# A change to a kernel

A Trainium2 kernel in Tile for eight cores. Each change is traced through the code before it is run; then its result is given, and at the end why.

## The inputs

From the reference program:

~~~python
D_MODEL = 1024
BATCH = 1
SEQ = 1024
DEPTH = 2
GRID_W = 64
HEAD_DIM = 64
BLOCK = 128
A_HEADS = 8
A_KV = 2
B_HEADS = 8
B_KV = 2
WINDOW = 128
C_HEADS = 16
NA_ROWS = 8
NA_COLS = 16
MEM_LEN = 256
M_HEADS = 4
M_HEAD_DIM = 128
MEM_W = M_HEADS * M_HEAD_DIM
REL_BUCKETS = 32
REL_MAX_DIST = 128
ROPE_THETA = 10000.0
EPS = 1e-6
MIX_EVEN = A_HEADS * HEAD_DIM + B_HEADS * HEAD_DIM + MEM_W
MIX_ODD = C_HEADS * HEAD_DIM + MEM_W
SPLIT_EVEN = [A_HEADS * HEAD_DIM, A_KV * HEAD_DIM, A_KV * HEAD_DIM,
              B_HEADS * HEAD_DIM, B_KV * HEAD_DIM, B_KV * HEAD_DIM,
              MEM_W, MIX_EVEN]
SPLIT_ODD = [C_HEADS * HEAD_DIM, C_HEADS * HEAD_DIM, C_HEADS * HEAD_DIM,
             MEM_W, MIX_ODD]
IN_EVEN = sum(SPLIT_EVEN)
IN_ODD = sum(SPLIT_ODD)
N_EVEN = (DEPTH + 1) // 2
N_ODD = DEPTH // 2
kernel_name = "hybrid_grid_encoder_block"
_drawn_inputs = setup_float32
def setup_float32(seed: int = 0) -> dict:
    key = jax.random.key(0)
    ks = jax.random.split(key, 16)
    f32 = jnp.float32
    nrm = lambda k, shp: jax.random.normal(k, shp, dtype=f32)
    return {
        "x": nrm(ks[0], (BATCH, SEQ, D_MODEL)),
        "mem": nrm(ks[1], (BATCH, MEM_LEN, D_MODEL)),
        "norm_gain": 1.0 + 0.05 * nrm(ks[2], (DEPTH, D_MODEL)),
        "mem_norm_gain": 1.0 + 0.05 * nrm(ks[3], (D_MODEL,)),
        "w_in_even": nrm(ks[4], (N_EVEN, D_MODEL, IN_EVEN)) * D_MODEL ** -0.5,
        "w_out_even": nrm(ks[5], (N_EVEN, MIX_EVEN, D_MODEL)) * MIX_EVEN ** -0.5,
        "q_norm_a": 1.0 + 0.05 * nrm(ks[6], (N_EVEN, HEAD_DIM)),
        "k_norm_a": 1.0 + 0.05 * nrm(ks[7], (N_EVEN, HEAD_DIM)),
        "sink_b": 0.5 * nrm(ks[8], (N_EVEN, B_HEADS)),
        "rel_bias": 0.5 * nrm(ks[9], (REL_BUCKETS, B_HEADS)),
        "w_in_odd": nrm(ks[10], (N_ODD, D_MODEL, IN_ODD)) * D_MODEL ** -0.5,
        "w_out_odd": nrm(ks[11], (N_ODD, MIX_ODD, D_MODEL)) * MIX_ODD ** -0.5,
        "rpb_c": 0.5 * nrm(ks[12], (N_ODD, C_HEADS, 2 * NA_ROWS - 1, 2 * NA_COLS - 1)),
        "w_mem_kv": nrm(ks[13], (DEPTH, D_MODEL, 2 * MEM_W)) * D_MODEL ** -0.5,
        "final_norm_gain": 1.0 + 0.05 * nrm(ks[14], (D_MODEL,)),
    }
def setup_float32(seed=0):
    import zlib
    import numpy as np
    out = dict(_drawn_inputs(seed))
    spreads = {}
    factors = {'norm_gain': 5.645,
     'mem_norm_gain': 8.0,
     'q_norm_a': 8.0,
     'k_norm_a': 8.0,
     'sink_b': 8.0,
     'rel_bias': 3.356}
    for name, (base, spread) in spreads.items():
        noise = np.random.default_rng([zlib.crc32(name.encode()), seed]).standard_normal(out[name].shape)
        drawn = base * np.exp(spread * noise) if base else spread * noise
        out[name] = __import__('jax').numpy.asarray(drawn.astype(out[name].dtype))
    for name, factor in factors.items():
        out[name] = (out[name] * factor).astype(out[name].dtype)
    return out
def setup_inputs():
    return {k: jnp.asarray(v).astype(jnp.bfloat16) for k, v in setup_float32(0).items()}
~~~

## The kernel

This version passes the check below. Parts that the changes do not touch are left out, as marked.

~~~python
import numpy as np
from concourse import bass, mybir
BF = mybir.dt.bfloat16
F16 = mybir.dt.float16
F32 = mybir.dt.float32
AF = mybir.ActivationFunctionType
ALU = mybir.AluOpType
AX = mybir.AxisListType
EPS = 1e-6
NEG = -1.0e9
GROUPS = [list(range(8))]
def input_shard_spec():
# ... lines 13 to 39 left out
def _c_mask():
    m = np.zeros((128, 2, 12, 3, 32), np.float32)
    for half in range(2):
        for ty, (strip, c0) in enumerate(((3, 32), (1, 8), (0, 0))):
            for r in range(8):
                for c in range(16):
                    row, col = half * 8 + r, strip * 16 + c
                    rs, cs = min(max(row - 4, 0), 8), min(max(col - 8, 0), 48)
                    kr = half * 4 + np.arange(12)
                    kc = c0 + np.arange(32)
                    ok = ((kr >= rs) & (kr < rs + 8))[:, None] & ((kc >= cs) & (kc < cs + 16))[None]
                    m[127 - (r * 16 + c), half, :, ty] = np.where(ok, 0.0, NEG)
    return m.reshape(128, 2304)
def kernel(tc, ins, outs):
    import ml_dtypes
    nc = tc.nc
    out = outs[0]
    bf = lambda a: np.ascontiguousarray(a).astype(ml_dtypes.bfloat16)
    d_rope = nc.inline_tensor(_rope_table(), name="rope_tab")
    d_oh = nc.inline_tensor(bf(_bucket_onehot()), name="bucket_oh")
    d_cm = nc.inline_tensor(bf(_c_mask()), name="c_mask")
    d_flip = nc.inline_tensor(bf(np.eye(128, dtype=np.float32)[::-1]), name="flip")
    d_id = nc.inline_tensor(np.eye(128, dtype=np.float16), name="ident")
    edge = np.zeros((8, 128, 2), np.float32)
    edge[0, :, 0] = NEG
    edge[7, :, 1] = NEG
    d_edge = nc.inline_tensor(edge.reshape(1024, 2), name="edge_tab")
    pid = nc.partition_id()
    from contextlib import ExitStack
    with ExitStack() as st:
# ... lines 70 to 82 stand in the diff
        def W(shape, dt, name, bufs=None, tag=None):
# ... lines 84 to 94 stand in the diff
            for b in held:
                after(d, b)
            return d
        def after(d, b):
            tc.add_manual_dep(
                d.ins, b.ins.name,
                mybir.DependencyInfo(mybir.DependencyClass.Sync, mybir.DependencyReason.DATA),
                reason="this load gives way to an exchange",
            )
        we = ins["w_in_even"][0].rearrange("(k p) n -> p k n", p=128)
        wo_ = ins["w_in_odd"][0].rearrange("(k p) n -> p k n", p=128)
        xt = T([128, 1024], BF, "xt")
        ld(out=xt[:], in_=ins["x"][0])
        gains = T([1, 4, 1024], BF, "gains")
        ld(out=gains[:, 0:2, :], in_=ins["norm_gain"][:, :].rearrange("(o a) d -> o a d", o=1))
        ident = T([128, 128], F16, "ident")
        ld(out=ident[:], in_=d_id[:])
        wkv = T([128, 8, 512], BF, "wkv")
        ld(out=wkv[:, :, 0:256], in_=we[:, :, 512:768])
        rope = T([128, 128], F32, "rope")
        ld(out=rope[:], in_=d_rope[bass.ds(pid * 128, 128), :])
        gqk = T([128, 2, 64], BF, "gqk")
        ld(out=gqk[:, 1, :], in_=ins["k_norm_a"][0].partition_broadcast(128))
        ld(out=wkv[:, :, 256:512], in_=we[:, :, 1280:1536])
        ld(out=gqk[:, 0, :], in_=ins["q_norm_a"][0].partition_broadcast(128))
        ld(out=gains[:, 2, :], in_=ins["mem_norm_gain"][:].rearrange("(o d) -> o d", o=1))
        ld(out=gains[:, 3, :], in_=ins["final_norm_gain"][:].rearrange("(o d) -> o d", o=1))
        wqa = T([128, 8, 512], BF, "wqa")
        ld(out=wqa[:], in_=we[:, :, 0:512])
        memt = T([128, 2, 1024], BF, "memt")
        ld(out=memt[:], in_=ins["mem"][0].rearrange("(j p) d -> p j d", p=128))
        relb = T([33, 8], BF, "relb")
        nc.vector.memset(relb[32:33, :], 1.0)
        ld(out=relb[0:32, :], in_=ins["rel_bias"][:, :])
        ohb = T([33, 512], BF, "ohb")
        ld(out=ohb[:], in_=d_oh[:])
        wm = T([128, 2, 8, 128], BF, "wm")
        for l in range(2):
            ld(out=wm[:, l], in_=ins["w_mem_kv"][l].rearrange("(k p) n -> p k n", p=128))
        wqb = T([128, 8, 512], BF, "wqb")
        wqm = [T([128, 8, 512], BF, "wqm0")]
        edg = T([128, 2], F32, "edg")
        sinkb = T([128, 8], BF, "sinkb")
        flip = T([128, 128], BF, "flip")
        wg0 = T([128, 3, 8, 512], BF, "wg0")
        wout = [T([128, 12, 1024], BF, "wout0")]
        def load_wg(i):
            ld(out=wg0[:, i], in_=we[:, :, 2048 + 512 * i : 2560 + 512 * i])
        def load_wout(l, order=(0, 1, 2)):
            src = ins["w_out_even" if l == 0 else "w_out_odd"][0].rearrange("(k p) n -> p k n", p=128)
            for i in order:
                ld(out=wout[l][:, 4 * i : 4 * i + 4, :], in_=src[:, 4 * i : 4 * i + 4, :])
        ones = T([1, 128], BF, "ones")
# ... lines 148 to 150 left out
        gb = [T([128, 1024], BF, f"gb{i}") for i in range(4)]
        def bcast_gain(i):
            for n in range(2):
                ps = accp()
                nc.tensor.matmul(ps[:], lhsT=ones[:], rhs=gains[:, i, 512 * n : 512 * n + 512], start=True, stop=True)
                if i == 0:
                    nc.vector.tensor_copy(gb[i][:, 512 * n : 512 * n + 512], ps[:])
                else:
                    nc.scalar.copy(gb[i][:, 512 * n : 512 * n + 512], ps[:])
        cgq, cgk = T([128, 2, 64], F32, "cgq"), T([128, 2, 64], F32, "cgk")
        for dst, gi, sc in ((cgk, 1, 8.0), (cgq, 0, 1.0)):
            nc.vector.scalar_tensor_tensor(
                out=dst[:, 0, :], in0=rope[:, 0:64], scalar=sc, in1=gqk[:, gi, :], op0=ALU.mult, op1=ALU.mult
            )
            for a in range(2):
                v = lambda ap: ap.rearrange("p (h a i) -> p h a i", h=2, a=2)
                nc.vector.scalar_tensor_tensor(
# ... lines 168 to 171 left out
                    op0=ALU.mult,
# ... lines 173 to 179 left out
        def norm_rows(src, gain, dst):
            ss = W([128, 1], F32, "nss")
            junk = W([128, 1024], BF, "njunk", bufs=1)
            nc.scalar.activation(junk[:], src, AF.Square, accum_out=ss[:])
            r = rsqrt_sum(ss[:], 1024, 1)
            for n in range(2):
                c = slice(512 * n, 512 * n + 512)
                nc.vector.scalar_tensor_tensor(
                    out=dst[:, c], in0=src[:, c], scalar=r[:], in1=gain[:, c], op0=ALU.mult, op1=ALU.mult
                )
# ... lines 190 to 203 left out
        def transpose8(src, dst):
            pt = tps()
            for n in range(2):
                for k in range(4 * n, 4 * n + 4):
                    nc.tensor.transpose(pt[:, 128 * k : 128 * k + 128], src[:, 128 * k : 128 * k + 128], ident[:])
                v = pt[:, 512 * n : 512 * n + 512].rearrange("p (k t) -> p k t", k=4)
                (nc.vector.tensor_copy if n == 0 else nc.scalar.copy)(dst[:, 4 * n : 4 * n + 4], v)
        def proj(hT, w):
            ps = accp()
            for k in range(8):
                nc.tensor.matmul(ps[:], lhsT=hT[:, k, :], rhs=w[:, k, :], start=(k == 0), stop=(k == 7))
            return ps
        bcast_gain(0)
        h0 = T([128, 1024], F16, "h0")
        norm_rows(xt[:], gb[0][:], h0[:])
        warm = T([128, 512], BF, "warm")
        nc.gpsimd.memset(warm[:], 0.0)
        pw = accp()
        for i in range(7):
            nc.tensor.matmul(pw[:], lhsT=warm[:, 0:128], rhs=warm[:], start=True, stop=True)
        hT0 = T([128, 8, 128], F16, "hT0")
        transpose8(h0, hT0[:])
        def rope_of(ps, nh, cg, add):
            t1 = W([128, nh, 64], F32, f"t1{nh}", bufs=1)
            t2 = W([128, nh, 64], F32, f"t2{nh}", bufs=1)
            nc.vector.tensor_tensor(
                t1[:], ps.rearrange("p (h d) -> p h d", h=nh), cg[:, 0, :].unsqueeze(1).to_broadcast([128, nh, 64]),
                op=ALU.mult,
            )
            cv = cg[:, 1, :].rearrange("p (f a i) -> p f a i", f=2, a=2)
            for a in range(2):
                nc.vector.tensor_tensor(
                    t2[:].rearrange("p h (f a i) -> p h f a i", f=2, a=2)[:, :, :, a, :],
                    ps.rearrange("p (h f a i) -> p h f a i", h=nh, f=2, a=2)[:, :, :, 1 - a, :],
                    cv[:, :, a, :].unsqueeze(1).to_broadcast([128, nh, 2, 16]),
                    op=ALU.mult,
                )
            add(t1[:], t1[:], t2[:], op=ALU.add)
            return t1
        pay = T([128, 512], F16, "pay")
        kk = T([128, 256], F16, "kk")
        pka = accp()
        for k in range(8):
            nc.tensor.matmul(pka[:, 0:128], lhsT=hT0[:, k, :], rhs=wkv[:, k, 0:128], start=(k == 0), stop=(k == 7))
        sq2 = W([128, 128], F32, "sq2", bufs=1)
        ss2 = W([128, 2], F32, "ss2", bufs=1)
        for h in range(2):
            c = slice(64 * h, 64 * h + 64)
            nc.scalar.activation(sq2[:, c], pka[:, c], AF.Square, accum_out=ss2[:, h : h + 1])
        r = rsqrt_sum(ss2[:], 64, 2)
        t = rope_of(pka[:, 0:128], 2, cgk, nc.vector.tensor_tensor)
        nc.vector.tensor_tensor(
            kk[:, 0:128].rearrange("p (h d) -> p h d", h=2), t[:], r[:].unsqueeze(2).to_broadcast([128, 2, 64]),
            op=ALU.mult,
        )
        ps = accp()
        for k in range(8):
            nc.tensor.matmul(ps[:, 0:384], lhsT=hT0[:, k, :], rhs=wkv[:, k, 128:512], start=(k == 0), stop=(k == 7))
        nc.scalar.copy(kk[:, 128:256], ps[:, 128:256])
        nc.scalar.mul(pay[:, 128:256], ps[:, 0:128], 0.5)
        nc.scalar.mul(pay[:, 384:512], ps[:, 256:384], 0.5)
        pt = tps()
        for j in (1, 0):
            nc.tensor.transpose(pt[:, 128 * j : 128 * j + 128], kk[:, 128 * j : 128 * j + 128], ident[:])
        nc.vector.tensor_copy(
            pay[:].rearrange("p (a b c) -> p a b c", a=2, b=2)[:, :, 0, :], pt[:, 0:256].rearrange("p (a c) -> p a c", a=2)
        )
        every = T([128, 10, 512], F16, "every")
        nc.gpsimd.memset(every[:, 0, 256:512], 0.0)
        nc.gpsimd.memset(every[:, 9, 256:512], 0.0)
        with tc.collective(replica_groups=GROUPS, shared_outs=[every[:, 1:9, :]], sems=1) as cc:
            (recv,) = cc.sems
            inc = cc.remote_dma_broadcast_einops(every[:, 1:9, :], pay[:], remote_sem=recv, repeat="R p f -> S p R f")
            cc.wait_inc(recv, 16, acquire=[every[:, 1:9, :]])
        def headpair_view(t):
            return t[:].rearrange("p (t g d) -> p g t d", t=4, g=2)
        def transpose4(src, dst):
            pt = tps()
            for j in range(4):
                nc.tensor.transpose(pt[:, 128 * j : 128 * j + 128], src[:, 128 * j : 128 * j + 128], ident[:])
            nc.vector.tensor_copy(dst, pt[:, 0:512].rearrange("p (t q) -> p t q", t=4))
        ps = proj(hT0, wqa)
# ... lines 286 to 323 stand in the diff
            nc.vector.scalar_tensor_tensor(out=dst, in0=th[:], scalar=1.0, in1=ps, op0=ALU.add, op1=ALU.mult)
# ... lines 325 to 367 stand in the diff
        ld(out=tdr[:].rearrange("h r c -> (h r) c"), in_=tz[:])
        wgm1 = T([128, 8, 512], BF, "wgm1")
        wqm.append(T([128, 8, 512], BF, "wqm1"))
        ld(out=wqm[1][:], in_=wo_[:, :, 3072:3584])
        ld(out=tdr[:, 4:19, 16:47], in_=ins["rpb_c"][0, bass.ds(pid * 2, 2), :, :])
        ld(out=wgm1[:], in_=wo_[:, :, 4608:5120])
        edr = dr.tile([2, 16, 23, 3, 32], BF, name="edr")
        for h in range(2):
            for y in range(3):
                ld(
                    out=edr[h, :, :, y, :],
                    in_=bass.AP(tdr[:].tensor, h * 23 * 64 + 8 * y, [[1, 16], [64, 23], [1, 32]]),
                )
        wqkvg = T([128, 8, 4, 128], BF, "wqkvg")
        def load_qkvg(j):
            ld(out=wqkvg[:, :, j, :], in_=wo_[:, :, bass.ds(pid * 128 + (0, 1024, 2048, 3584)[j], 128)])
        load_qkvg(1)
        load_qkvg(0)
        wout.append(T([128, 12, 1024], BF, "wout1"))
        cmask = T([128, 2304], BF, "cmask")
        biasC = T([128, 2, 2, 12, 3, 32], BF, "biasC")
        def load_biasC():
            ld(out=cmask[:], in_=d_cm[:])
            for h in range(2):
                for half in range(2):
                    ld(
                        out=biasC[:, h, half].rearrange("p a y b -> p (a y b)"),
                        in_=bass.AP(
                            edr[:].tensor, h * 35328 + (0 if half else 384), [[96, 8], [2208, 16], [1, 1152]]
                        ),
                    )
            for h in range(2):
                bc = biasC[:, h].rearrange("p u a y b -> p (u a y b)")
                nc.gpsimd.tensor_tensor(bc, bc, cmask[:], op=ALU.add)
        def evac_on(eng, dst, src):
            if eng == "v":
                nc.vector.tensor_copy(dst, src)
            else:
                nc.scalar.copy(dst, src)
        def transposes(P, n, engs):
            pt = tps()
            for j in range(n):
                nc.tensor.transpose(pt[:, 128 * j : 128 * j + 128], P(j), ident[:])
            PTs = W([128, 1024], F16, "PTs", bufs=3)
            a = 0
            for e, c in engs:
                evac_on(e, PTs[:, a : a + 128 * c], pt[:, a : a + 128 * c])
                a += 128 * c
            return PTs
        def pv(dst, PTs, j0, n, vchunk):
            for j in range(n):
                nc.tensor.matmul(
                    dst, lhsT=PTs[:, 128 * (j0 + j) : 128 * (j0 + j) + 128], rhs=vchunk(j),
                    start=(j == 0), stop=(j == n - 1),
                )
        def recip(dn, n):
            rd = W([128, n], F32, f"rd{n}", bufs=4)
            nc.vector.reciprocal(rd[:], dn)
            return rd
        def gated(dst, acc, rd, gate):
            nc.vector.scalar_tensor_tensor(out=dst, in0=acc, scalar=rd, in1=gate, op0=ALU.mult, op1=ALU.mult)
        def pair_attention(t, L, score, bias, vchunk, engs):
            S = sps()
            Sv = S[:].rearrange("p (g k) -> p g k", g=2)
            for g in range(2):
                q, k = score(g)
                nc.tensor.matmul(Sv[:, g, 0:L], lhsT=q, rhs=k, start=True, stop=False)
            for g in range(2):
                nc.tensor.matmul(Sv[:, g, 0:L], lhsT=flip[:], rhs=bias(g), start=False, stop=True)
            nm = W([128, 2], F32, "nm2", bufs=4)
            nc.vector.tensor_reduce(nm[:], Sv[:, :, 0:L], axis=AX.X, op=ALU.max, negate=True)
            dn = W([128, 2], F32, "dn2", bufs=4)
            P = W([128, 1024], F16, "P", bufs=3)
            for g in range(2):
                nc.scalar.activation(
                    P[:, 512 * g : 512 * g + L], Sv[:, g, 0:L], AF.Exp, bias=nm[:, g : g + 1], scale=1.0,
                    accum_out=dn[:, g : g + 1],
                )
            PTs = transposes(lambda j: P[:, 512 * (j // 3) + 128 * (j % 3) : 512 * (j // 3) + 128 * (j % 3) + 128], 6, engs)
            acc = accp()
            for g in range(2):
# ... lines 449 to 455 stand in the diff
                    nc.tensor.matmul(
                        SS[g][:, 512 * j : 512 * j + 512],
                        lhsT=qaT[64 * g : 64 * g + 64, t, :],
                        rhs=every[64 * g : 64 * g + 64, 1 + 4 * j : 5 + 4 * j, 0:128],
                        start=True,
                        stop=True,
                    )
            for g in range(2):
                h = 4 * g + t
                nm = W([128, 1], F32, "nm", bufs=4)
                nc.vector.tensor_reduce(nm[:], SS[g][:], axis=AX.X, op=ALU.max, negate=True)
                dn = W([128, 1], F32, "dn", bufs=4)
                P = W([128, 1024], F16, "P", bufs=3)
                nc.scalar.activation(P[:], SS[g][:], AF.Exp, bias=nm[:], scale=1.0, accum_out=dn[:])
                PTs = transposes(lambda j: P[:, 128 * j : 128 * j + 128], 8, (("v", 4), ("s", 4)))
                acc = accp()
# ... lines 472 to 493 stand in the diff
            for j in range(2):
                for h in range(4):
                    nc.tensor.transpose(
                        pt[:, 512 * j + 128 * h : 512 * j + 128 * h + 128],
                        mall[:, 4 + h, 256 * l + 128 * j : 256 * l + 128 * j + 128],
                        ident[:],
                    )
            nc.scalar.mul(mvs[l][:].rearrange("p j c -> p (j c)"), pt[:], 0.5)
        def mem_attention(qmT, l, gate, y, yoff):
            S = sps()
            for h in range(4):
                nc.tensor.matmul(
                    S[:, 256 * h : 256 * h + 256], lhsT=qmT[:, h, :], rhs=mall[:, h, 256 * l : 256 * l + 256],
                    start=True, stop=True,
                )
            nm = W([128, 4], F32, "nm4")
            nc.vector.tensor_reduce(nm[:], S[:].rearrange("p (h k) -> p h k", h=4), axis=AX.X, op=ALU.max, negate=True)
            dn = W([128, 4], F32, "dn4")
            P = W([128, 1024], F16, "P", bufs=3)
            for h in range(4):
                nc.scalar.activation(
                    P[:, 256 * h : 256 * h + 256], S[:, 256 * h : 256 * h + 256], AF.Exp, bias=nm[:, h : h + 1],
                    scale=1.0, accum_out=dn[:, h : h + 1],
                )
            PTs = transposes(lambda j: P[:, 128 * j : 128 * j + 128], 8, (("v", 4), ("v", 4)))
            acc = accp()
            for h in range(4):
                pv(acc[:, 128 * h : 128 * h + 128], PTs, 2 * h, 2, lambda j: mvs[l][:, j, 128 * h : 128 * h + 128])
            rd = recip(dn[:], 4)
# ... lines 523 to 544 stand in the diff
        transpose8(h1, hT1[:])
        hall = T([128, 8, 8, 128], F16, "hall")
        with tc.collective(replica_groups=GROUPS, shared_outs=[hall[:]], sems=1) as cc:
            (recv,) = cc.sems
            cc.remote_dma_broadcast_einops(
                hall[:].rearrange("p r k t -> p r (k t)"), hT1[:].rearrange("p k t -> p (k t)"),
                remote_sem=recv, repeat="R p f -> S p R f",
            )
            cc.wait_inc(recv, 16, acquire=[hall[:]])
        qmT1 = mem_queries(hT1, 1)
        gsm = T([128, 512], F16, "gsm")
        ps = proj(hT1, wgm1)
        gate_of(ps[:], gsm[:])
        ym = T([128, 512], F16, "ym")
        mem_attention(qmT1, 1, gsm, ym, 0)
        yTm = T([128, 4, 128], F16, "yTm")
        transpose4(ym, yTm[:])
        load_qkvg(2)
        load_qkvg(3)
        load_biasC()
        qTc = T([128, 2, 4, 128], F16, "qTc")
        kTc = T([128, 1024], F16, "kTc")
        gTc = T([128, 1024], F16, "gTc")
        def projT(j, half):
            ps = accp()
            for k in range(8):
                nc.tensor.matmul(
                    ps[:], lhsT=wqkvg[:, k, j, :], rhs=hall[:, 4 * half : 4 * half + 4, k, :],
                    start=(k == 0), stop=(k == 7),
                )
            return ps
        for half in range(2):
            ps = projT(1, half)
            hold = nc.scalar.copy(kTc[:, 512 * half : 512 * half + 512], ps[:])
        def do_q(half):
# ... lines 580 to 586 stand in the diff
        c0s = (0, 8, 24, 32)
        vs = T([128, 4, 4, 128], F16, "vs")
        vT = T([128, 4, 512], F16, "vT")
        for half in range(2):
            ps = projT(2, half)
            pvw = ps[:].rearrange("p (r c) -> p r c", c=64)
            for s in range(4):
                dst = vT[:, s, 256 * half : 256 * half + 256].rearrange("p (r c) -> p r c", c=32)
                if s % 2:
                    nc.scalar.mul(dst, pvw[:, :, c0s[s] : c0s[s] + 32], 0.5)
                else:
                    nc.vector.tensor_scalar(dst, pvw[:, :, c0s[s] : c0s[s] + 32], 0.5, None, op0=ALU.mult)
        for s2 in range(2):
            pt = tps()
            for j in range(8):
# ... lines 602 to 607 stand in the diff
        held.clear()
# ... lines 609 to 646 stand in the diff
            cc.remote_dma_broadcast_einops(
                yTr[:], yTc[:].rearrange("p (s t) -> p s t", s=8), remote_sem=recv, rearrange="R p S f -> S p R f"
            )
            cc.wait_inc(recv, 16, acquire=[yTr[:]])
        x2 = T([128, 1024], F32, "x2")
        for n in range(2):
            ps = accp()
            for i in range(12):
                k = (8, 9, 10, 11, 0, 1, 2, 3, 4, 5, 6, 7)[i]
                lh = yTm[:, k - 8, :] if k >= 8 else yTr[:, k, :]
                nc.tensor.matmul(
                    ps[:], lhsT=lh, rhs=wout[1][:, k, 512 * n : 512 * n + 512], start=(i == 0), stop=(i == 11)
                )
            nc.vector.tensor_tensor(x2[:, 512 * n : 512 * n + 512], ps[:], x1[:, 512 * n : 512 * n + 512], op=ALU.add)
        ob = T([128, 1024], BF, "ob")
        norm_halves(x2[:], gb[3][:], ob[:])
        oall = T([128, 8, 1024], BF, "oall")
        with tc.collective(replica_groups=GROUPS, shared_outs=[oall[:]], sems=1) as cc:
            (recv,) = cc.sems
            cc.remote_dma_broadcast_einops(oall[:], ob[:], remote_sem=recv, repeat="R p f -> S p R f")
            cc.wait_inc(recv, 16, acquire=[oall[:]])
        nc.sync.dma_start(out=out[0].rearrange("(r p) d -> p r d", p=128), in_=oall[:])
~~~

## The check

Each version is built for the chip and then run in the instruction-level simulator with its race detector on. The run must end, and the outputs must be finite and agree with the reference within bounds. A version can fail by a data race, a semaphore race, a deadlock, NaN or inf, wrong values, a read of memory that it has not written, or a refusal by the build. The simulator fills memory that was never written with NaN and refuses most reads of bytes that still belong to an earlier tile. Tile gives a tile its slot at its first write; tiles of one tag take their slots in the order in which the code first writes them, while other ready work may be reordered; a deadlock over slots is found when the kernel is built.

## Change 1, to the kernel above

~~~diff
--- before.py
+++ after.py
@@ -70,13 +70,12 @@
         cp = st.enter_context(tc.sbuf_pool(name="const", bufs=1))
         wk = st.enter_context(tc.sbuf_pool(name="work", bufs=2))
         pS = st.enter_context(tc.psum_pool(name="pS", bufs=2))
-        pT = st.enter_context(tc.psum_pool(name="pT", bufs=2))
-        pA = st.enter_context(tc.psum_pool(name="pA", bufs=2))
+        pG = st.enter_context(tc.psum_pool(name="pG", bufs=4))
         dr = st.enter_context(tc.tile_pool(name="dram", bufs=1, space=bass.MemoryType.DRAM))
         shared = {
             "wqkvg": "wkv", "wgm1": "wqa", "wqm1": "wqb", "wout1": "wg0", "hall": "wout0", "oall": "wout0",
             "gains": "mall", "x1": "memT", "x2": "memn", "vT": "biasB", "vs": "memt", "qTc": "h0", "kTc": "hT0",
-            "gTc": "xt", "yTc": "h1", "yTr": "hT1", "ob": "h0", "yT0": "cmask",
+            "gTc": "xt", "sbr": "every", "yTc": "h1", "yTr": "hT1", "ob": "h0", "yT0": "cmask",
         }
         def T(shape, dt, name):
             return cp.tile(shape, dt, name=name, tag=shared.get(name, name))
@@ -84,11 +83,11 @@
             kw = {} if bufs is None else {"bufs": bufs}
             return wk.tile(shape, dt, name=name, tag=tag or name, **kw)
         def accp():
-            return pA.tile([128, 512], F32, name="acc", tag="acc")
+            return pG.tile([128, 512], F32, name="acc", tag="G")
         def sps():
             return pS.tile([128, 1024], F32, name="S", tag="S")
         def tps():
-            return pT.tile([128, 1024], F16, name="PT", tag="PT")
+            return pG.tile([128, 1024], F16, name="PT", tag="G")
         held = []
         def ld(**kw):
             d = nc.sync.dma_start(**kw)
@@ -286,38 +285,35 @@
         qa = T([128, 512], F16, "qa")
         sq8 = W([128, 8, 64], F32, "sq8", bufs=1, tag="th")
         nc.scalar.activation(sq8[:].rearrange("p h d -> p (h d)"), ps[:], AF.Square)
-        t = rope_of(ps[:], 8, cgq, nc.gpsimd.tensor_tensor)
         ss8 = W([128, 8], F32, "ss8", bufs=1)
         hold = nc.vector.reduce_sum(ss8[:], sq8[:], axis=AX.X)
         r = rsqrt_sum(ss8[:], 64, 8)
+        t = rope_of(ps[:], 8, cgq, nc.vector.tensor_tensor)
         nc.vector.tensor_tensor(
             headpair_view(qa), t[:].rearrange("p (g t) d -> p g t d", g=2),
             r[:].rearrange("p (g t) -> p g t", g=2).unsqueeze(3).to_broadcast([128, 2, 4, 64]), op=ALU.mult,
         )
         qaT = T([128, 4, 128], F16, "qaT")
         transpose4(qa, qaT[:])
+        gs0 = T([128, 1536], F16, "gs0")
+        ps = accp()
+        nc.tensor.matmul(ps[0:8, :], lhsT=relb[:], rhs=ohb[:], start=True, stop=True)
+        fb = T([8, 512], BF, "fb")
+        nc.vector.tensor_copy(fb[:], ps[0:8, :])
+        fbd = dr.tile([8, 512], BF, name="fbd")
+        biasB = T([128, 8, 385], BF, "biasB")
+        ld(out=fbd[:], in_=fb[:])
         held.append(hold)
         load_wg(0)
         ld(out=wqb[:], in_=we[:, :, 768:1280])
-        held.clear()
-        bcast_gain(2)
-        gs0 = T([128, 1536], F16, "gs0")
-        memn = T([128, 2, 1024], F16, "memn")
-        memT = T([128, 8, 256], F16, "memT")
-        for j in range(2):
-            norm_rows(memt[:, j, :], gb[2][:], memn[:, j, :])
-            transpose8(memn[:, j, :], memT[:, :, 128 * j : 128 * j + 128])
-        mpay = T([128, 512], F16, "mpay")
-        for l in range(2):
-            ps = accp()
-            for k in range(8):
-                nc.tensor.matmul(ps[:, 0:256], lhsT=wm[:, l, k, :], rhs=memT[:, k, :], start=(k == 0), stop=(k == 7))
-            nc.scalar.copy(mpay[:, 256 * l : 256 * l + 256], ps[:, 0:256])
-        mall = T([128, 8, 512], F16, "mall")
-        with tc.collective(replica_groups=GROUPS, shared_outs=[mall[:]], sems=1) as cc:
-            (recv,) = cc.sems
-            cc.remote_dma_broadcast_einops(mall[:], mpay[:], remote_sem=recv, repeat="R p f -> S p R f")
-            cc.wait_inc(recv, 16, acquire=[mall[:]])
+        ld(out=biasB[:, :, 0:384], in_=bass.AP(fbd[:].tensor, 0, [[1, 128], [512, 8], [1, 384]]))
+        ld(out=edg[:], in_=d_edge[bass.ds(pid * 128, 128), :])
+        ld(out=sinkb[:], in_=ins["sink_b"][0].partition_broadcast(128))
+        ld(out=flip[:], in_=d_flip[:])
+        load_wg(2)
+        ld(out=wqm[0][:], in_=we[:, :, 1536:2048])
+        load_wg(1)
+        load_wout(0)
         def gate_of(ps, dst):
             th = W([128, 512], F32, "th", bufs=1)
             nc.scalar.activation(th[:], ps, AF.Tanh, scale=0.5)
@@ -325,43 +321,6 @@
         def gate0(i):
             ps = proj(hT0, wg0[:, i])
             gate_of(ps[:], gs0[:, 512 * i : 512 * i + 512])
-        gate0(0)
-        load_wg(1)
-        ps = accp()
-        nc.tensor.matmul(ps[0:8, :], lhsT=relb[:], rhs=ohb[:], start=True, stop=True)
-        fb = T([8, 512], BF, "fb")
-        nc.vector.tensor_copy(fb[:], ps[0:8, :])
-        fbd = dr.tile([8, 512], BF, name="fbd")
-        ld(out=fbd[:], in_=fb[:])
-        biasB = T([128, 8, 385], BF, "biasB")
-        ld(out=biasB[:, :, 0:384], in_=bass.AP(fbd[:].tensor, 0, [[1, 128], [512, 8], [1, 384]]))
-        ld(out=wqm[0][:], in_=we[:, :, 1536:2048])
-        ld(out=edg[:], in_=d_edge[bass.ds(pid * 128, 128), :])
-        ld(out=flip[:], in_=d_flip[:])
-        ld(out=sinkb[:], in_=ins["sink_b"][0].partition_broadcast(128))
-        load_wg(2)
-        load_wout(0)
-        nc.gpsimd.tensor_copy(biasB[:, :, 384], sinkb[:])
-        nc.vector.tensor_scalar_add(biasB[:, :, 0:128], biasB[:, :, 0:128], edg[:, 0:1])
-        nc.vector.tensor_scalar_add(biasB[:, :, 256:384], biasB[:, :, 256:384], edg[:, 1:2])
-        ps = proj(hT0, wqb)
-        q_ps = ps
-        qb = T([128, 512], F16, "qb")
-        nc.scalar.mul(headpair_view(qb), ps[:].rearrange("p (g t d) -> p g t d", g=2, t=4), 0.125)
-        qbT = T([128, 4, 128], F16, "qbT")
-        transpose4(qb, qbT[:])
-        def mem_queries(hT, l):
-            ps = proj(hT, wqm[l])
-            qm = W([128, 512], F16, "qm")
-            nc.scalar.mul(qm[:], ps[:], 128.0**-0.5)
-            qmT = W([128, 4, 128], F16, "qmT")
-            transpose4(qm, qmT[:])
-            return qmT
-        bcast_gain(1)
-        bcast_gain(3)
-        qmT0 = mem_queries(hT0, 0)
-        gate0(1)
-        gate0(2)
         tz = T([46, 64], BF, "tz")
         nc.gpsimd.memset(tz[:], 0.0)
         tdr = dr.tile([2, 23, 64], BF, name="tdr")
@@ -449,7 +408,7 @@
                 pv(acc[:, 64 * g : 64 * g + 64], PTs, 3 * g, 3, lambda j: vchunk(g, j))
             return acc, recip(dn[:], 2)
         y0 = T([128, 1536], F16, "y0")
-        for t in range(4):
+        def attention_a(t):
             SS = [sps(), sps()]
             for j in range(2):
                 for g in range(2):
@@ -472,22 +431,48 @@
                 pv(acc[:, 0:64], PTs, 0, 8, lambda j: every[:, 1 + j, 128 + 64 * g : 192 + 64 * g])
                 rd = recip(dn[:], 1)
                 gated(y0[:, 64 * h : 64 * h + 64], acc[:, 0:64], rd[:], gs0[:, 64 * h : 64 * h + 64])
-        kwin = T([128, 385], F16, "kwin")
-        vwin = T([128, 3, 128], F16, "vwin")
-        nc.vector.memset(kwin[:, 384:385], 0.0)
-        nc.gpsimd.tensor_copy(kwin[:, 0:384].rearrange("p (a b) -> p a b", a=3), every[:, bass.ds(pid, 3), 256:384])
-        nc.gpsimd.tensor_copy(vwin[:], every[:, bass.ds(pid, 3), 384:512])
-        for t in range(4):
-            acc, rd = pair_attention(
-                t, 385,
-                lambda g: (qbT[64 * g : 64 * g + 64, t, :], kwin[64 * g : 64 * g + 64, :]),
-                lambda g: biasB[:, 4 * g + t, :],
-                lambda g, j: vwin[:, j, 64 * g : 64 * g + 64],
-                (("v", 3), ("s", 3)),
-            )
-            for g in range(2):
-                o = 512 + 64 * (4 * g + t)
-                gated(y0[:, o : o + 64], acc[:, 64 * g : 64 * g + 64], rd[:, g : g + 1], gs0[:, o : o + 64])
+        gate0(0)
+        attention_a(0)
+        bcast_gain(2)
+        bcast_gain(1)
+        bcast_gain(3)
+        memn = T([128, 2, 1024], F16, "memn")
+        memT = T([128, 8, 256], F16, "memT")
+        for j in range(2):
+            norm_rows(memt[:, j, :], gb[2][:], memn[:, j, :])
+            transpose8(memn[:, j, :], memT[:, :, 128 * j : 128 * j + 128])
+        mpay = T([128, 512], F16, "mpay")
+        for l in range(2):
+            ps = accp()
+            for k in range(8):
+                nc.tensor.matmul(ps[:, 0:256], lhsT=wm[:, l, k, :], rhs=memT[:, k, :], start=(k == 0), stop=(k == 7))
+            nc.scalar.copy(mpay[:, 256 * l : 256 * l + 256], ps[:, 0:256])
+        mall = T([128, 8, 512], F16, "mall")
+        with tc.collective(replica_groups=GROUPS, shared_outs=[mall[:]], sems=1) as cc:
+            (recv,) = cc.sems
+            cc.remote_dma_broadcast_einops(mall[:], mpay[:], remote_sem=recv, repeat="R p f -> S p R f")
+            cc.wait_inc(recv, 16, acquire=[mall[:]])
+        attention_a(1)
+        ps = proj(hT0, wqb)
+        q_ps = ps
+        qb = T([128, 512], F16, "qb")
+        nc.scalar.mul(headpair_view(qb), ps[:].rearrange("p (g t d) -> p g t d", g=2, t=4), 0.125)
+        qbT = T([128, 4, 128], F16, "qbT")
+        transpose4(qb, qbT[:])
+        attention_a(2)
+        def mem_queries(hT, l):
+            ps = proj(hT, wqm[l])
+            qm = W([128, 512], F16, "qm")
+            nc.scalar.mul(qm[:], ps[:], 128.0**-0.5)
+            qmT = W([128, 4, 128], F16, "qmT")
+            transpose4(qm, qmT[:])
+            return qmT
+        qmT0 = mem_queries(hT0, 0)
+        gate0(2)
+        attention_a(3)
+        nc.gpsimd.tensor_copy(biasB[:, :, 384], sinkb[:])
+        nc.vector.tensor_scalar_add(biasB[:, :, 0:128], biasB[:, :, 0:128], edg[:, 0:1])
+        nc.vector.tensor_scalar_add(biasB[:, :, 256:384], biasB[:, :, 256:384], edg[:, 1:2])
         mvs = [T([128, 2, 512], F16, "mv0"), T([128, 2, 512], F16, "mv1")]
         for l in range(2):
             pt = tps()
@@ -523,22 +508,40 @@
             for h in range(4):
                 o = 128 * h
                 gated(y[:, yoff + o : yoff + o + 128], acc[:, o : o + 128], rd[:, h : h + 1], gate[:, o : o + 128])
+        mem_attention(qmT0, 0, gs0[:, 1024:1536], y0, 1024)
+        gate0(1)
         yT0 = T([128, 12, 128], F16, "yT0")
-        for i in range(2):
-            transpose4(y0[:, 512 * i : 512 * i + 512], yT0[:, 4 * i : 4 * i + 4, :])
-        po = sps()
-        for n in range(2):
-            c = slice(512 * n, 512 * n + 512)
-            for k in range(8):
-                nc.tensor.matmul(po[:, c], lhsT=yT0[:, k, :], rhs=wout[0][:, k, c], start=(k == 0), stop=False)
-        mem_attention(qmT0, 0, gs0[:, 1024:1536], y0, 1024)
+        x1 = T([128, 1024], F32, "x1")
+        def out_piece(src, ks):
+            for n in range(2):
+                c = slice(512 * n, 512 * n + 512)
+                ps = accp()
+                for i, k in enumerate(ks):
+                    nc.tensor.matmul(
+                        ps[:], lhsT=yT0[:, k, :], rhs=wout[0][:, k, c], start=(i == 0), stop=(i == len(ks) - 1)
+                    )
+                nc.vector.tensor_tensor(x1[:, c], ps[:], src[:, c], op=ALU.add)
+        transpose4(y0[:, 0:512], yT0[:, 0:4, :])
         transpose4(y0[:, 1024:1536], yT0[:, 8:12, :])
-        x1 = T([128, 1024], F32, "x1")
-        for n in range(2):
-            c = slice(512 * n, 512 * n + 512)
-            for k in range(8, 12):
-                nc.tensor.matmul(po[:, c], lhsT=yT0[:, k, :], rhs=wout[0][:, k, c], start=False, stop=(k == 11))
-            nc.vector.tensor_tensor(x1[:, c], po[:, c], xt[:, c], op=ALU.add)
+        kwin = T([128, 385], F16, "kwin")
+        vwin = T([128, 3, 128], F16, "vwin")
+        nc.vector.memset(kwin[:, 384:385], 0.0)
+        nc.gpsimd.tensor_copy(kwin[:, 0:384].rearrange("p (a b) -> p a b", a=3), every[:, bass.ds(pid, 3), 256:384])
+        nc.gpsimd.tensor_copy(vwin[:], every[:, bass.ds(pid, 3), 384:512])
+        for t in range(4):
+            acc, rd = pair_attention(
+                t, 385,
+                lambda g: (qbT[64 * g : 64 * g + 64, t, :], kwin[64 * g : 64 * g + 64, :]),
+                lambda g: biasB[:, 4 * g + t, :],
+                lambda g, j: vwin[:, j, 64 * g : 64 * g + 64],
+                (("v", 3), ("s", 3)),
+            )
+            for g in range(2):
+                o = 512 + 64 * (4 * g + t)
+                gated(y0[:, o : o + 64], acc[:, 64 * g : 64 * g + 64], rd[:, g : g + 1], gs0[:, o : o + 64])
+        out_piece(xt, (0, 1, 2, 3, 8, 9, 10, 11))
+        transpose4(y0[:, 512:1024], yT0[:, 4:8, :])
+        out_piece(x1, (4, 5, 6, 7))
         h1 = T([128, 1024], F16, "h1")
         norm_halves(x1[:], gb[1][:], h1[:])
         hT1 = T([128, 8, 128], F16, "hT1")
@@ -580,7 +583,7 @@
             ps = projT(0, half)
             nc.scalar.mul(
                 qTc[:, half].rearrange("p s (r c) -> p r s c", c=16),
-                ps[:].rearrange("p (r s c) -> p r s c", r=8, s=4),
+                ps[:].rearrange("p (r s c) -> p r s c", r=8, s=4)[:, ::-1, :, ::-1],
                 0.125,
             )
         do_q(0)
@@ -602,6 +605,61 @@
                 s, rc = 2 * s2 + j // 4, j % 4
                 nc.tensor.transpose(pt[:, 128 * j : 128 * j + 128], vT[:, s, 128 * rc : 128 * rc + 128], ident[:])
             nc.vector.tensor_copy(vs[:, 2 * s2 : 2 * s2 + 2].rearrange("p s r c -> p (s r c)"), pt[:])
+        yTc = T([128, 1024], F16, "yTc")
+        sbr = T([128, 3, 2, 384], F32, "sbr")
+        def attention_c(half, s):
+            S = sps()
+            sb = sbr[:, (4 * half + s) % 3]
+            nm = W([128, 2], F32, "nm2", bufs=4)
+            dn = W([128, 2], F32, "dn2", bufs=4)
+            P = W([128, 1024], F16, "P", bufs=3)
+            for h in range(2):
+                nc.tensor.matmul(
+                    S[:, 512 * h : 512 * h + 384],
+                    lhsT=qTc[64 * h : 64 * h + 64, half, s, :],
+                    rhs=kTc[64 * h : 64 * h + 64, 256 * half : 256 * half + 768].rearrange(
+                        "p (r c) -> p r c", c=64
+                    )[:, :, c0s[s] : c0s[s] + 32],
+                    start=True, stop=True,
+                )
+            for h in range(2):
+                nc.vector.tensor_tensor_reduce(
+                    out=sb[:, h].rearrange("p (a b) -> p a b", a=12),
+                    in0=S[:, 512 * h : 512 * h + 384].rearrange("p (a b) -> p a b", a=12),
+                    in1=biasC[:, h, half, :, (2, 1, 1, 0)[s], :],
+                    op0=ALU.add, op1=ALU.min, scale=-1.0, scalar=3.0e38, accum_out=nm[:, h : h + 1],
+                )
+                nc.scalar.activation(
+                    P[:, 384 * h : 384 * h + 384], sb[:, h], AF.Exp, bias=nm[:, h : h + 1], scale=-1.0,
+                    accum_out=dn[:, h : h + 1],
+                )
+            PTs = transposes(lambda j: P[:, 128 * j : 128 * j + 128], 6, (("s", 6),) if s % 2 else (("v", 6),))
+            acc = accp()
+            for h in range(2):
+                pv(acc[:, 64 * h : 64 * h + 64], PTs, 3 * h, 3, lambda j: vs[:, s, half + j, 64 * h : 64 * h + 64])
+            rd = recip(dn[:], 2)
+            nc.vector.tensor_tensor(
+                yts[half][:, s].rearrange("p (g d) -> p g d", g=2),
+                acc[:, 0:128].rearrange("p (g d) -> p g d", g=2),
+                rd[:].unsqueeze(2).to_broadcast([128, 2, 64]),
+                op=ALU.mult,
+            )
+        def finish_c(half):
+            pt = tps()
+            for s in range(4):
+                nc.tensor.transpose(pt[:, 128 * s : 128 * s + 128], yts[half][:, s, :], ident[:])
+            vw = lambda ap: ap[:, 512 * half : 512 * half + 512].rearrange("p (r s c) -> p s r c", r=8, s=4)
+            for s2 in range(2):
+                c = slice(2 * s2, 2 * s2 + 2)
+                nc.vector.tensor_tensor(
+                    vw(yTc[:])[:, c],
+                    pt[:, 0:512].rearrange("p (s r c) -> p s r c", s=4, r=8)[:, c, ::-1, ::-1],
+                    vw(gTc[:])[:, c],
+                    op=ALU.mult,
+                )
+        yts = [W([128, 4, 128], F16, "yt"), W([128, 4, 128], F16, "yt")]
+        for s in range(4):
+            attention_c(0, s)
         do_q(1)
         held.append(hold)
         load_wout(1, (2, 0, 1))
@@ -609,38 +667,11 @@
         for half in range(2):
             ps = projT(3, half)
             gate_of(ps[:], gTc[:, 512 * half : 512 * half + 512])
-        yTc = T([128, 1024], F16, "yTc")
-        for half in range(2):
-            yt = W([128, 4, 128], F16, "yt")
-            for s in range(4):
-                acc, rd = pair_attention(
-                    s, 384,
-                    lambda h: (
-                        qTc[64 * h : 64 * h + 64, half, s, :],
-                        kTc[64 * h : 64 * h + 64, 256 * half : 256 * half + 768].rearrange(
-                            "p (r c) -> p r c", c=64
-                        )[:, :, c0s[s] : c0s[s] + 32],
-                    ),
-                    lambda h: biasC[:, h, half, :, (2, 1, 1, 0)[s], :],
-                    lambda h, j: vs[:, s, half + j, 64 * h : 64 * h + 64],
-                    (("s", 6),) if s % 4 else (("v", 6),),
-                )
-                nc.vector.tensor_tensor(
-                    yt[:, s].rearrange("p (g d) -> p g d", g=2),
-                    acc[:, 0:128].rearrange("p (g d) -> p g d", g=2),
-                    rd[:].unsqueeze(2).to_broadcast([128, 2, 64]),
-                    op=ALU.mult,
-                )
-            pt = tps()
-            for s in range(4):
-                nc.tensor.transpose(pt[:, 128 * s : 128 * s + 128], yt[:, s, :], ident[:])
-            vw = lambda ap: ap[:, 512 * half : 512 * half + 512].rearrange("p (r s c) -> p s r c", r=8, s=4)
-            for s2 in range(2):
-                c = slice(2 * s2, 2 * s2 + 2)
-                nc.vector.tensor_tensor(
-                    vw(yTc[:])[:, c], pt[:, 0:512].rearrange("p (s r c) -> p s r c", s=4, r=8)[:, c], vw(gTc[:])[:, c],
-                    op=ALU.mult,
-                )
+        for s in range(4):
+            attention_c(1, s)
+            if s == 1:
+                finish_c(0)
+        finish_c(1)
         yTr = T([128, 8, 128], F16, "yTr")
         with tc.collective(replica_groups=GROUPS, shared_outs=[yTr[:]], sems=1) as cc:
             (recv,) = cc.sems
~~~

### Trace

1. Hunks in order.
 - Pools: `pT` and `pA` (two buffers each) become `pG`, four buffers, tag "G". `sbr` takes tag "every".
 - Head: query-A rope add moves from GpSimd to VectorE. The `fb`/`fbd`/`biasB` block and most loads move up. One `held.clear()` goes. The memory block moves down.
 - Middle: `mem_queries`, `qb`, `bcast_gain(1)`, `bcast_gain(3)` and the gates move down, so the `tz`/`wqm[1]` block now precedes them.
 - Attention A becomes `attention_a(t)`, interleaved with the memory exchange. Attention B moves after `mem_attention`.
 - Output: `po` is replaced by `out_piece`, which accumulates in `x1`.
 - C: query is reversed on evacuation. `attention_c`/`finish_c` use `tensor_tensor_reduce` and `sbr`. The `do_q(1)` and `gTc` work falls between the halves.

2. PSUM space. `S` is 1024 x 4 = 4096 bytes, two banks, times 2 = 4 banks. `acc` is 512 x 4 = 2048 and `PT` 1024 x 2 = 2048, one bank each, times 4 = 4 banks. The total is 8, exactly what the Trainium skill gives per partition.

3. Can four shared "G" slots lock? `attention_a` per g: `pt` is written, evacuated into `PTs`, then `acc` is written and read by `gated`. `pair_attention` and `attention_c` do the same. `rope_of` holds `ps` while `transpose4` takes another slot only after `ps` was read. No consumer of one G tile needs more than one later G tile, so four slots suffice. Do stale bits matter when a transpose tile is followed by an `acc`? Every new group begins with `start=True`; the two `pv` groups in one `acc` run one after the other on disjoint columns, so the second clear touches bits only, and the first sum is complete.

4. `held`. `held.append(hold)` now stays in force from `load_wg(0)` until the later `held.clear()` after `load_wout(1, (2, 0, 1))`. Each load in between additionally waits for `reduce_sum(ss8)`. Does that reduce need one of those loads? It reads `sq8`, from `proj(hT0, wqa)`; `wqa` was loaded before the append. No cycle. `ld(out=fbd[:], in_=fb[:])` precedes the append.

5. Tag "wqb". `ld(out=wqm[1][:], ...)` now stands before `ps = proj(hT0, wqb)` in the code, with one buffer. The load must wait for the release of `wqb`. Does that projection need anything behind the load? It needs `wqb` (loaded earlier), `hT0`, and a G slot. G tiles ahead of it: `gate0(0)` (`load_wg(0)`, earlier), `attention_a(0)` and `(1)` (`every`, `qaT`), gains (loaded at the top), memory projections (`memt`, `wm`, loaded at the top). Loads behind it and ahead of that projection in the code are `rpb_c`, `wgm1`, `edr` and `wqkvg`; neither the projection nor the work ahead of it on PE reads any of them. So the load merely stalls until PE has done the projection. The tag "wqa" for `wgm1` has its only reader earlier.

6. Tag "mall". `gains` is read by `bcast_gain(2)`, `(1)`, `(3)`, all now before the `mall` exchange, so its slot is free. `x1` on "memT" (4096 bytes each) is first written in `out_piece`, after the `mpay` matmuls. `yT0` precedes `cmask`, whose load comes in `load_biasC()`. `vT` on "biasB" comes after attention B.

7. "every" now carries `sbr`: 3 x 2 x 384 x 4 = 9216 bytes, against 10 x 512 x 2 = 10240. Last reads of `every` are the `kwin`/`vwin` copies and `attention_a(3)`, both earlier in the code than `attention_c(0, 0)`. Could a peer still write into it? `cc.wait_inc(recv, 16, acquire=...)` ended the only exchange into it. Rotation: trips 0, 1, 2 take rows 0, 1, 2; trip 3 takes row 0 again, same tile, so the write follows the earlier Exp read through tracked access; the last trip, 7, takes row 1.

8. Attention A/B data. `gs0` columns 0:512 come from `gate0(0)` before `attention_a(0)`; 1024:1536 from `gate0(2)` before `mem_attention`; 512:1024 from `gate0(1)` before the B loop. `biasB` column 384 and the edge additions are written before `pair_attention` reads 385 columns. `qbT` is written before B, and `kwin` column 384 is memset. `flip` is loaded and B still uses it. `mvs` reads `mall` after the exchange.

9. `out_piece(xt, (0,1,2,3,8,9,10,11))`: `yT0` rows 0:4 and 8:12 are written by the two transposes before it. It writes `x1 = ps + xt`. Then rows 4:8 are transposed and `out_piece(x1, (4,5,6,7))` adds in place, element for element. All twelve chunks count once. One PSUM input per instruction.

10. Does dropping `flip` in C keep rows matched? The mask sits at `m[127 - (r * 16 + c)]`, and formerly `flip` turned it. Now query (r, c) is stored at (7-r)*16 + (15-c) = 127-(r*16+c), through `[:, ::-1, :, ::-1]`. For r=0, c=0 that is row 127; r=7, c=15 gives row 0. The match is exact. The pattern has three free dims (8, 4, 16) with negative steps on the source; the Trainium skill reports backward steps in engine reads, and gives ±1 as a legal unit step. Whether the slice syntax accepts them rests on the builder.

11. `tensor_tensor_reduce`: in0 [128,12,32] in PSUM, in1 `biasC` [128,12,32] in SBUF, out fp32 SBUF. The Trainium skill allows at most one PSUM tensor input; there is one. With the scale applied to the sum before the reduction, out = -(S+bias), and min from 3.0e38 gives -max. Exp with `scale=-1.0` and `bias=nm` then yields exp(score - max), at most 1; masked entries give exp of about -1e9, which is 0. If scale fell elsewhere, values would break; `scale=-1.0` on both lines is consistent only with the first reading.

12. PE writes for h=0 (rows 0) and h=1 (rows 64) go to columns 0:384 and 512:896, different banks, so row tiles never share one. P columns 0:768 are written and six blocks read. `vs[:, s, half + j]` peaks at 1+2 = 3 of 4.

13. `finish_c`: transposes put query q in column 128s+q; `[:, c, ::-1, ::-1]` restores (r, c). `gTc` is in natural order and is filled before `finish_c(0)`, which is called after trip s=1 of half 1. Both `yts` come from one tag with two buffers, so neither displaces the other. `do_q(1)` precedes `attention_c(1, 0)`, and `hall` lives until `oall`.

14. The rope add on VectorE has SBUF operands all starting at partition 0, so the quadrant hang clause for two SBUF inputs does not apply. `reduce_sum` now precedes the rope; `ps` still has all its readers ordered.

15. Weighing. No fault was found on any traced path. The riskiest new access is the `wqm[1]` load ahead of the last `wqb` reader, closed by `ps = proj(hT0, wqb)`, which needs nothing from behind that load. Residual risks are the reversed slices and the scale order of `tensor_tensor_reduce`. The forecast is a pass.

Verdict before the run: it passes the check (chance of passing: 78 in 100).

### Result

The version passed the check.

## Why change 1 passed

A near version deadlocked:

~~~text
concourse.bass_interp.DeadlockException: Deadlock detected!
Tile mall_469 (needed by I-470, InstRemoteDMABroadcastHostgenTriggerAnt from kernel.py::449) is waiting for a slot of tag 'mall' (without tag= or offset=, a tile's tag is its name) of pool 'const' (bufs=1); all of that tag's slots are held by gains_117.
If the tiles on a line above must be live at the same time, raise bufs= for their tag or give some of them another tag.
Core 0, ins I-472, InstRemoteDMABroadcastHostgenTriggerAnt from kernel.py::451 deadlocked waiting for instruction I-470, InstRemoteDMABroadcastHostgenTriggerAnt from kernel.py::449 to complete in instruction I-472
[cut]
~~~

From that version to this one:

~~~diff
--- before.py
+++ after.py
@@ -432,7 +432,9 @@
                 rd = recip(dn[:], 1)
                 gated(y0[:, 64 * h : 64 * h + 64], acc[:, 0:64], rd[:], gs0[:, 64 * h : 64 * h + 64])
+        gate0(0)
         attention_a(0)
-        gate0(0)
         bcast_gain(2)
+        bcast_gain(1)
+        bcast_gain(3)
         memn = T([128, 2, 1024], F16, "memn")
         memT = T([128, 8, 256], F16, "memT")
@@ -520,6 +522,4 @@
                     )
                 nc.vector.tensor_tensor(x1[:, c], ps[:], src[:, c], op=ALU.add)
-        bcast_gain(1)
-        bcast_gain(3)
         transpose4(y0[:, 0:512], yT0[:, 0:4, :])
         transpose4(y0[:, 1024:1536], yT0[:, 8:12, :])
~~~

The version holds most narrowly at the tag "mall". `shared` maps "gains" to "mall", and the pool `const` has `bufs=1`, so `mall` gets its slot only after every reader of `gains` is done. The readers are the `bcast_gain` matmuls with `rhs=gains[:, i, ...]`. Here `bcast_gain(2)`, `bcast_gain(1)` and `bcast_gain(3)` all stand before `mall = T([128, 8, 512], F16, "mall")` and its broadcast, so `gains` can be released.

The near version had only `bcast_gain(2)` there. Its `bcast_gain(1)` and `bcast_gain(3)` stood after `out_piece`, behind `mem_attention`, which reads `mall`. So `gains` stayed live past the tile that needed its slot. The message says just that: `mall_469` waits for a slot of tag 'mall', "all of that tag's slots are held by gains_117". The cycle closes through the tag "G": tiles of one tag are first written in code order, so the `acc` of the late `bcast_gain(1)` cannot be written before the earlier `pt` of the `mvs` loop, whose transposes read `mall`. The cut message does not print that leg; it follows from the slot rule. The move of `gate0(0)` in the same diff concerns neither tile; it puts the write of `gs0` columns 0:512 ahead of `attention_a(0)`, which reads some of them. The rule comes from the message and the stated slot rule: tiles of one tag with one buffer cannot be live together.

The trace in hindsight. The forecast was right; step 6 decided it: "`gains` is read by `bcast_gain(2)`, `(1)`, `(3)`, all now before the `mall` exchange". Step 7 reaches the right end by an inexact reason in "ended the only exchange into it": `cc.wait_inc` executes nothing by itself. This core's later reads of `every` wait for the count, and `sbr` takes the slot only after those reads. Step 15 ranks the `wqm[1]` load as the riskiest new access and leaves out the "mall" slot, where the near run failed. The pass settles the doubts on the reversed slices and the scale order, in the simulator; no run on a chip is shown. Step 10's slice syntax and step 11's scale order were guesses.

To carry over. When a change moves an exchange or the readers of a tile that shares a one-buffer tag, check that every reader of the old tile can run without the new one. A reader that stands after the new tile's first write in the code, as `proj(hT0, wqb)` does after the `wqm[1]` load, is safe only if nothing it must wait for, by data, tag order or queue, needs the new tile.
